# A change to a kernel

A Trainium2 kernel in Tile. Each change is traced through the code before it is run; then its result is given, and at the end why.

## The inputs

From the reference program:

~~~python
D_MODEL = 1024
BATCH = 1
SEQ = 512
DEPTH = 1
CTX_LEN = 256
GRID_W = 64
ROPE_BASE = 10000.0
NORM_EPS = 1e-6
DA_HEADS = 4
DA_QK_DIM = 64
DA_V_DIM = 2 * DA_QK_DIM
DA_WIDTH = DA_HEADS * DA_V_DIM
Q_BLOCK = 128
GLA_HEADS = 4
GLA_K_DIM = 64
GLA_V_DIM = 128
GLA_WIDTH = GLA_HEADS * GLA_V_DIM
GLA_GATE_RANK = 16
GLA_GATE_TAU = 16.0
GLA_CHUNK = 64
MIX_WIDTH = DA_WIDTH + GLA_WIDTH
IN_PROJ_SIZES = (DA_HEADS * 2 * DA_QK_DIM, DA_HEADS * 2 * DA_QK_DIM, DA_WIDTH,
                 GLA_HEADS * GLA_K_DIM, GLA_HEADS * GLA_K_DIM, GLA_WIDTH, GLA_WIDTH,
                 GLA_GATE_RANK, GLA_GATE_RANK)
IN_PROJ_DIM = sum(IN_PROJ_SIZES)
N_GROUPS = 4
EXPERTS_PER_GROUP = 8
N_EXPERTS = N_GROUPS * EXPERTS_PER_GROUP
TOP_K = 2
EXPERT_HIDDEN = 512
DISPATCH_BLOCK = 128
DEPTH_2 = 2
D_FF = 2816
FFN_RES_SCALE = 0.5
A_HEADS = 8
A_HEAD_DIM = 64
A_PATTERNS = ((128, 1), (512, 4), (2048, 16))
A_BLOCK = 128
B_HEADS = 4
B_HEAD_DIM = 128
B_CONV = 4
B_CHUNK = 64
C_GROUPS = 4
def setup_inputs(seed=0):
    out = dict(first_inputs(seed))
    for name, value in second_inputs(seed + 1).items():
        if name != "x":
            out[name + "_2"] = value
    return out
def setup_inputs(seed=0):
    import zlib
    import numpy as np
    out = dict(_drawn_inputs(seed))
    spreads = {}
    factors = {'norm_mix_g': 3.892,
     'da_lambda': 6.947,
     'da_subln_g': 36.155,
     'gla_gate_b': 3.247,
     'gla_norm_g': 8.0,
     'router_group_b': 44.168,
     'router_expert_b': 29.824,
     'odd_conv_b_2': 3.826,
     'odd_d_skip_2': 9.578,
     'norm_ffn_g': 8.0}
    for name, (base, spread) in spreads.items():
        noise = np.random.default_rng([zlib.crc32(name.encode()), seed]).standard_normal(out[name].shape)
        drawn = base * np.exp(spread * noise) if base else spread * noise
        out[name] = jnp.asarray(drawn.astype(out[name].dtype))
    for name, factor in factors.items():
        out[name] = (out[name] * factor).astype(out[name].dtype)
    return out
~~~

## The kernel

This version passes the check below. Parts that the changes do not touch are left out, as marked.

~~~python
from contextlib import ExitStack
import concourse.bass as bass
import concourse.tile as tile
from concourse import mybir
F32 = mybir.dt.float32
F32R = mybir.dt.float32r
I32 = mybir.dt.int32
AF = mybir.ActivationFunctionType
OP = mybir.AluOpType
AX = mybir.AxisListType
PSUM = bass.MemoryType.PSUM
EPS = 1e-6
D = 1024
KD = D // 128
T = 512
NT = T // 128
# ... lines 17 to 41 left out
def weave(*streams):
    live = [[0, n, g] for g, n in streams]
    while live:
        s = min(live, key=lambda s: s[0] / s[1])
        try:
            next(s[2])
            s[0] += 1
        except StopIteration:
            live.remove(s)
def chain(*gens):
    for g in gens:
        yield from g
def drain(gen):
    for _ in gen:
        pass
class Env:
    def __init__(self, ctx, tc, cst, wbufs, whbufs, heap):
# ... lines 59 to 63 left out
        at = (self.nc.sbuf_base + 31) // 32 * 32
        self.nc.alloc_sbuf_tensor("arena", [128, words], F32)
        self.arena = at
# ... lines 67 to 72 stand in the diff
        self.himore = [w0 + i * 2048 for i in range(whbufs // 2)]
        self.nslot = heap
        self.free_at = {i: 0 for i in range(heap)}
        self.clock = 0
# ... lines 77 to 81 left out
        self.banks(mm=range(0, 4), aux=range(4, 8))
# ... lines 83 to 92 left out
    def rare(self, first, last):
        o, e = NCONST[first][0], NCONST[last][1]
        t = self.g("rare", n=(e - o + 511) // 512)
        self.nc.sync.dma_start(t[:, 0:e - o], self.cst_src[:, o:e])
        return t, lambda name: t[:, NCONST[name][0] - o:NCONST[name][1] - o]
# ... lines 98 to 114 stand in the diff
                last = max(self.free_at[i + k] for k in range(n))
                tear = i % min(n, 4) > 0 or n == 1 and i ^ 1 in self.free_at
                age = (zone, last > self.clock - 8, tear, last)
                if best is None or age < best[0]:
                    best = (age, i)
        if best is None and brief and lo:
            return self.g(name, dt, n)
        assert best is not None, (name, n, sorted(self.free_at), [(v[1], v[3]) for v in self.held.values()])
        i = best[1]
        for k in range(n):
            del self.free_at[i + k]
        self.low = min(self.low, len(self.free_at))
# ... lines 127 to 129 left out
    def free(self, *aps):
        self.clock += 1
        for ap in aps:
            _, i, n, _ = self.held.pop(id(ap))
            for k in range(n):
                self.free_at[i + k] = self.clock
    def small(self, shape, name, dt=F32, bufs=2):
        return self.tmp.tile(shape, dt, name=name, bufs=bufs)
# ... lines 138 to 156 left out
        for r0 in range(0, n, 128):
# ... lines 158 to 164 left out
    def banks(self, **sets):
        self.sets = {k: list(v) for k, v in sets.items()}
    def bank(self, which="mm"):
        s = self.sets[which]
        s.append(s.pop(0))
        return self.ps.tile([128, 512], F32, tag=f"b{s[-1]}", name="bank", bufs=1)
    def aux(self):
        return self.bank("aux")
    def split(self, hi, lo, src):
        self.nc.scalar.copy(hi, src)
        self.nc.vector.tensor_tensor(lo, src, hi, op=OP.subtract)
    def more_raw(self, n):
        self.ring = self.himore + self.ring
        self.lend(n)
    def lend(self, n):
        for i in range(n):
            ap = self.g("once", n=4)
            self.once.append((self.held[id(ap)][1] * 512, ap))
    def less_raw(self):
        self.ring = [o for o in self.ring if o not in self.himore]
    def used_w(self, *views):
        for v in views:
            for i, (w, ap) in enumerate(self.lent):
                if w is v:
# ... lines 189 to 201 stand in the diff
        self.nc.sync.dma_start(v, src.rearrange("(k p) f -> p k f", p=128))
        return v, r
    def load_split(self, src, kt, w, pw=None):
        v, lov = self.load_w(src, kt, w)
        pieces = {}
        pw = pw or min(w, 128 if kt == 8 else 512)
        pk = min(kt, 1024 // pw)
        for c in range(0, w, pw):
            for k in range(0, kt, pk):
                kn = min(pk, kt - k)
                cn = min(pw, w - c)
                self.hiring.append(self.hiring.pop(0))
                h = self.place("whi", kn * cn, F32R, self.hiring[-1]).rearrange("p (k f) -> p k f", k=kn)
                self.nc.scalar.copy(h, v[:, k:k + kn, c:c + cn])
                self.nc.vector.tensor_tensor(lov[:, k:k + kn, c:c + cn], v[:, k:k + kn, c:c + cn], h,
                                             op=OP.subtract)
                pieces[k // pk, c // pw] = h
        def at(k, c0, c1):
            c = c0 // pw
            return pieces[k // pk, c][:, k % pk, c0 - c * pw:c1 - c * pw], lov[:, k, c0:c1]
        at.raw = v
        return at
    def mm3(self, out, pairs):
        n = len(pairs)
        for i, (ah, al, bh, bl) in enumerate(pairs):
            self.nc.tensor.matmul(out, ah, bh, start=i == 0, stop=False)
            self.nc.tensor.matmul(out, ah, bl, start=False, stop=False)
            self.nc.tensor.matmul(out, al, bh, start=False, stop=i == n - 1)
    def rstd(self, out, ssum, n, scale=1.0):
        k = 1.0 / (scale * scale)
        self.nc.scalar.activation(out, ssum, AF.Sqrt, bias=self.eps_col(EPS * k), scale=k / n)
        self.nc.vector.reciprocal(out, out)
# ... lines 234 to 246 left out
    def rstd_v(self, out, ssum, n, eps=EPS):
        v = self.small([128, 16], "rqv", bufs=4)[:, :out.shape[1]]
        self.nc.vector.tensor_scalar(v, ssum, 1.0 / n, eps, op0=OP.mult, op1=OP.add)
        self.rsqrt(out, v)
    def eps_col(self, v):
        if v not in self._eps:
            t = self.const.tile([128, 1], F32, name=f"eps{len(self._eps)}")
            self.nc.gpsimd.memset(t, v)
            self._eps[v] = t
        return self._eps[v]
# ... lines 257 to 276 left out
    def sum_squares(self, src, junk, parts=1):
        nc = self.nc
        ss = self.small([128, parts], "n_ss", bufs=4)
# ... lines 280 to 284 left out
    def row_scale(self, ss, n, scale=1.0):
        rs = self.small([128, 1], "n_rs", bufs=4)
# ... lines 287 to 291 left out
    def norm_rows(self, src, gain=None, ss=None, xn=None):
# ... lines 293 to 296 left out
        rs = self.row_scale(ss, D)
# ... lines 298 to 306 left out
    def norm_to_T(self, src, t, gain, xh, xl, ss=None, xn=None):
        xn = self.norm_rows(src, gain, ss, xn)
        xh, xl = (v.rearrange("p (k t) -> p k t", k=KD) for v in (xh, xl))
        tt = slice(t * 128, (t + 1) * 128)
# ... lines 311 to 320 left out
        ss = self.small([128, 2], "n_ss", bufs=4)
# ... lines 322 to 324 left out
        rs = self.row_scale(ss, D, scale)
        ss = self.small([128, 2], "n_ss", bufs=4)
# ... lines 327 to 338 left out
def proj_T(E, w, c0, xh, xl, evac):
    at = E.load_split(w[:, c0:c0 + 256], KD, 256)
    for m in range(2):
        bank = E.bank()
        E.mm3(bank, [at(k, m * 128, m * 128 + 128) + (xh[:, k, :], xl[:, k, :]) for k in range(KD)])
        evac(m, bank)
        yield
def proj_T1(E, w, c0, xh, xl):
    at = E.load_split(w[:, c0:c0 + 128], KD, 128)
    bank = E.bank()
    E.mm3(bank, [at(k, 0, 128) + (xh[:, k, :], xl[:, k, :]) for k in range(KD)])
    return bank
def proj_tok(E, w, c0, xh, xl, evac):
    at = E.load_split(w[:, c0:c0 + 256], KD, 256, pw=256)
    for i in range(NT // 2):
        bank = E.bank()
        for j in range(2):
            tt = slice((2 * i + j) * 128, (2 * i + j + 1) * 128)
            E.mm3(bank[:, j * 256:(j + 1) * 256], [(xh[:, k, tt], xl[:, k, tt]) + at(k, 0, 256) for k in range(KD)])
        evac(i, bank)
        yield
def conv4(E, bank, col, bias=0.0):
    nc = E.nc
    cv, th = E.g("cv"), E.g("th")
    nc.scalar.activation(cv, bank, AF.Identity, scale=col(3), bias=bias)
# ... lines 364 to 369 left out
def silu2(E, out, x):
    E.nc.scalar.activation(out, x, AF.Tanh, scale=0.5)
    E.nc.vector.scalar_tensor_tensor(out, out, 1.0, x, op0=OP.add, op1=OP.mult)
# ... lines 373 to 376 left out
    nc.scalar.activation(t, t, AF.Exp, scale=-1.0)
    nc.scalar.activation(t, t, AF.Ln, bias=E.eps_col(1.0))
# ... lines 379 to 381 left out
        for at, banks in jobs:
# ... lines 383 to 387 left out
        self.E, self.wg, self.wu, self.wd = E, wg, wu, wd
# ... lines 389 to 391 left out
        self.first = self.load(0)
    def product(self, pg, pu, acts, view):
        E, nc = self.E, self.E.nc
# ... lines 395 to 401 left out
        E = self.E
# ... lines 403 to 419 left out
        E, nc = self.E, self.E.nc
# ... lines 421 to 463 left out
    tt = slice(t * 128, (t + 1) * 128)
# ... lines 465 to 470 left out
def blk(t, i):
    return t[:, i * 128:(i + 1) * 128]
def tiles4(t):
    return t.rearrange("p (a b) -> p a b", a=4)
class Even:
    def __init__(self, E, a):
        self.E, self.w, self.wout = E, a["even_w_in"], a["even_w_out"]
        self.a = a
    def preload(self):
        E = self.E
        self.first = [E.load_split(self.w[:, 3592 - 128:3592], KD, 128), E.load_split(self.w[:, 2048:2304], KD, 256)]
    def scalars(self, bank):
        E, nc, a = self.E, self.E.nc, self.a
# ... lines 484 to 486 left out
        raw = E.g("raw")
# ... lines 488 to 501 left out
        nc.vector.tensor_tensor(g, g, alog.unsqueeze(1).to_broadcast(sh), op=OP.mult)
# ... lines 503 to 527 left out
        E = self.E
# ... lines 529 to 539 left out
        E, nc = self.E, self.E.nc
# ... lines 541 to 550 left out
        E, nc = self.E, self.E.nc
        st = {}
        aux = lambda: E.bank(f"B{h % 2}")
# ... lines 554 to 641 left out
        pu, pw = aux(), aux()
# ... lines 643 to 653 left out
        E, nc = self.E, self.E.nc
        ring = [E.g("dring") for i in range(3)]
        cut = lambda i, c: ring[i][:, (c % 2) * 256:(c % 2) * 256 + 256]
        st3 = lambda i, c: cut(i, c).rearrange("p (a b) -> p a b", a=2)
        S = st3(0, 1)
# ... lines 659 to 697 left out
    def gate(self, j):
        E, nc = self.E, self.E.nc
        out = []
        def evac(i, bank):
            z = E.g("zg")
            silu2(E, z, bank)
            nc.gpsimd.tensor_tensor(tiles4(z), tiles4(z), self.hw.unsqueeze(1).to_broadcast([128, 4, 128]), op=OP.mult)
            out.append(z)
        yield from proj_tok(E, self.w, 3072 + j * 256, self.xh, self.xl, evac)
        self.zg = out
    def finish(self, j):
        E, nc = self.E, self.E.nc
# ... lines 710 to 741 left out
        E, nc = self.E, self.E.nc
        out = ([], [], [])
        def evac_to(dst):
            def evac(i, bank):
                t = E.g("qkva")
                nc.scalar.copy(t, bank)
                dst.append(t)
# ... lines 749 to 753 left out
    def attention(self, j):
        E, nc = self.E, self.E.nc
        qa, ka, va = self.qkva.pop(j)
        lnc = self.rare("lnc")
        for m in range(2):
            pts = []
            for e in range(2):
                es = slice(e * 64, e * 64 + 64)
# ... lines 762 to 788 left out
            for jt in range(NT):
                for e in range(2):
                    c0 = (jt % 2) * 256 + (2 * m + e) * 64
# ... lines 792 to 800 left out
    def run(self, x, y, done, preload, before_out):
        E = self.E
# ... lines 803 to 806 left out
        E.nc.gpsimd.tensor_scalar(self.hw, self.hw, 0.5, None, op0=OP.mult)
        out = self.start()
        E.banks(mm=(0, 1), S=(0, 1), T=(2, 3, 4), B=(5, 6, 7), B0=(2, 3, 4), B1=(5, 6, 7))
        self.st, self.qkva = {}, {}
        drain(self.qkv(0, "q", out))
        prep = lambda h, o: self.prep(h, *(o[n, h % 2] for n in "qkv"))
        weave((prep(0, out), 12), (prep(1, out), 12), (self.attn_proj(0), 6))
        nxt = {}
        weave((self.scan(self.pair(0)), 8), (chain(self.qkv(1, "kvq", nxt), self.gate(0)), 8))
# ... lines 816 to 823 stand in the diff
        drain(out_part(E, self.wout, self.o, y, 0, preload, done))
    def pair(self, j):
        return self.st[2 * j], self.st[2 * j + 1]
def out_part(E, w, o, y, part, preload=None, done=None):
    nc = E.nc
    r0 = part * 512
    ch = [E.load_split(w[r0 + k * 128:r0 + (k + 2) * 128, :], 2, D, pw=512) for k in range(0, 4, 2)]
    if preload:
        preload()
    ops = []
    for k in range(4):
        ops.append((E.g("oh", F32R), E.g("ol", F32R)))
        E.split(*ops[k], o[4 * part + k])
        E.free(o[4 * part + k])
    for t in range(NT):
        tt = slice(t * 128, (t + 1) * 128)
# ... lines 840 to 853 left out
class Odd:
    def __init__(self, E, a):
        self.E, self.a, self.w = E, a, a["odd_w_in"]
    def preload(self):
        E = self.E
        self.first = [E.load_split(self.w[:, c:c + 128], KD, 128) for c in (5152 - 128, 4096, 4608)]
    def start(self):
        E = self.E
        x = E.load_split(self.w[:, 2048:2304], KD, 256)
        banks = [[E.bank()] for i in range(3)] + [[E.bank(), E.aux()]]
# ... lines 864 to 866 left out
        drain(self.group_BC(0, self.conv_bank(banks[1][0], 16), self.conv_bank(banks[2][0], 20)))
        drain(self.quad_in(0, banks[3]))
    def scalars(self, bank):
        E, nc, a = self.E, self.E.nc, self.a
# ... lines 871 to 882 left out
        raw = E.g("raw")
# ... lines 884 to 893 left out
        nc.scalar.activation(av, av, AF.Exp, scale=-1.0)
        nc.scalar.activation(av, av, AF.Ln, bias=E.eps_col(1.0))
        nc.vector.scalar_tensor_tensor(self.dt, x, 0.0, av, op0=OP.max, op1=OP.add)
        nc.vector.tensor_tensor(av, self.dt, alog.unsqueeze(1).to_broadcast(sh), op=OP.mult)
# ... lines 898 to 921 left out
        E, nc = self.E, self.E.nc
# ... lines 923 to 939 left out
    def quad_in(self, q, banks=None):
        E, nc = self.E, self.E.nc
# ... lines 942 to 944 left out
        def evac(m, bank):
            i = 2 * q + m
            cv = conv4(E, bank, lambda k: cw[:, k * 24 + i:k * 24 + i + 1], cb[:, i:i + 1])
            p = E.aux()
            for t in range(NT):
                E.transpose(blk(p, t), blk(cv, t))
            for i2 in range(2):
                nc.scalar.copy(xv[i2][:, :, m * 128:(m + 1) * 128],
                               p[:, i2 * 256:i2 * 256 + 256].rearrange("p (a c) -> p a c", a=2))
            E.free(cv)
# ... lines 955 to 967 left out
        E, nc = self.E, self.E.nc
# ... lines 969 to 974 left out
        S = None
# ... lines 976 to 1052 left out
        E, nc = self.E, self.E.nc
        gw = E.g("gw")
        src = self.a["odd_out_norm_w"]
        nc.sync.dma_start(gw, bass.AP(tensor=src.tensor, offset=src.offset + g * 512, ap=[[0, 128], [1, 512]]))
        w = self.a["odd_w_out"]
        ch = [E.load_split(w[g * 512:(g + 1) * 512, c * 512:(c + 1) * 512], 4, 512) for c in range(2)]
# ... lines 1059 to 1088 left out
    def run(self, x, acc, done, preload, before_out):
        E = self.E
        self.xh, self.xl = (t.rearrange("p (k t) -> p k t", k=KD) for t in x)
        self.start()
        E.banks(mm=(0, 1), aux=(2, 3), Q=(4, 5, 6, 7))
# ... lines 1094 to 1111 left out
        E.banks(mm=range(0, 4), aux=range(4, 8))
        before_out()
        drain(self.group_out(3, y, acc, done, preload))
L = 256
LC = L // 128
# ... lines 1117 to 1126 left out
class Mixer1:
    def __init__(self, E, a):
        self.E, self.a, self.w = E, a, a["w_in"]
    def mod_start(self):
        E, nc, a = self.E, self.E.nc, self.a
# ... lines 1132 to 1139 left out
        nc.scalar.activation(self.sT[:, :, 0:2], p[:, 0:16].rearrange("p (a k) -> p k a", a=2), AF.Silu)
        self.bada = E.cols("bada", a["b_ada"].rearrange("a (i p) -> (a i) p", p=128))
        self.gmix = E.cols("gmix", a["norm_mix_g"].rearrange("a (k p) -> (a k) p", p=128))
        self.mc = E.const.tile([128, 48, 2], F32, name="mc")
# ... lines 1144 to 1159 stand in the diff
            src = p.rearrange("p (b j x) -> p j b x", b=4, j=4)[:, :, :, row]
            nc.vector.tensor_tensor(self.mc[:, r * 16:(r + 1) * 16, row].rearrange("p (j b) -> p j b", j=4), src,
                                    self.bada[:, r * 16:(r + 1) * 16].rearrange("p (j b) -> p j b", j=4), op=OP.add)
        if r > 0:
            self.gate_row(m, r, (None, 0, 2)[r])
        E.free(m)
        yield
    def gate_row(self, m, r, j0):
        E, nc = self.E, self.E.nc
        b = E.g("brow")
        src = self.a["b_ada"]
        d = E.dram.tile([2, 512], F32, name=f"gate{r}")
        for i in range(2):
            at = slice(32 * (j0 + i), 32 * (j0 + i) + 1)
# ... lines 1174 to 1179 left out
    def gate(self, r):
        t = self.E.g("gate", n=2)
        d = self.rows[r]
        self.E.nc.sync.dma_start(t, bass.AP(tensor=d.tensor, offset=d.offset, ap=[[0, 128], [1, 1024]]))
        return t
    def inputs_start(self):
        E, nc, a = self.E, self.E.nc, self.a
        self.xh_, self.xl_ = E.new_x()
        self.xh, self.xl = (t.rearrange("p (k t) -> p k t", k=KD) for t in (self.xh_, self.xl_))
        self.ch_, self.cl_ = E.g("ch", F32R, 4), E.g("cl", F32R, 4)
        self.ch, self.cl = (t.rearrange("p (k t) -> p k t", k=KD) for t in (self.ch_, self.cl_))
        self.raw = []
        for src, n in ((a["ctx"][0], LC), (a["x"][0], NT)):
# ... lines 1193 to 1199 left out
            raw = E.g("xraw", n=KD * n // 4)
# ... lines 1201 to 1207 left out
    def inputs_mod(self):
        E, nc = self.E, self.E.nc
        sc = E.const.tile([128, KD, 2], F32, name="msc")
        nc.vector.tensor_scalar(sc, self.mc[:, 8:16, :], 1.0, None, op0=OP.add)
        nc.vector.tensor_tensor(sc, sc, self.gmix.unsqueeze(2).to_broadcast([128, KD, 2]), op=OP.mult)
        for k in range(KD):
            for row, raw, n, xh, xl in ((0, self.raw[1], NT, self.xh, self.xl), (1, self.raw[0], LC, self.ch, self.cl)):
                f = raw[:, k * n * 128:(k + 1) * n * 128]
                scale, bias = sc[:, k, row:row + 1], self.mc[:, k, row:row + 1]
# ... lines 1217 to 1220 left out
    def proj_T(self, c0, ncol, lat, ctx, at=None):
        E = self.E
        at = at or E.load_split(self.w[:, c0:c0 + ncol], KD, ncol)
        for m in range(ncol // 128):
            ms = (m * 128, m * 128 + 128)
            if lat is not None:
                bank = E.bank()
                E.mm3(bank, [at(k, *ms) + (self.xh[:, k, :], self.xl[:, k, :]) for k in range(KD)])
                lat(m, bank)
                yield
            if ctx is not None:
                bank = E.bank()
                E.mm3(bank[:, :L], [at(k, *ms) + (self.ch[:, k, :], self.cl[:, k, :]) for k in range(KD)])
                ctx(m, bank[:, :L])
                yield
    def proj_tok(self, c0, func, ctx):
        E = self.E
        at = E.load_split(self.w[:, c0:c0 + 256], KD, 256, pw=256)
        for i in range(3 if ctx else 2):
            xh, xl = (self.ch, self.cl) if i == 2 else (self.xh, self.xl)
            bank = E.bank()
            for j in range(2):
                t = j if i == 2 else 2 * i + j
                tt = slice(t * 128, (t + 1) * 128)
                E.mm3(bank[:, j * 256:(j + 1) * 256], [(xh[:, k, tt], xl[:, k, tt]) + at(k, 0, 256)
# ... lines 1246 to 1259 stand in the diff
        E, nc, a = self.E, self.E.nc, self.a
        self.w2 = E.g("w2")
        nc.gpsimd.memset(self.w2[96:128, :], 0.0)
        for d in range(2):
            nc.sync.dma_start(self.w2[96 + 16 * d:112 + 16 * d, d * 256:(d + 1) * 256], a["gla_gate_w2"][d])
        self.gb = E.g("gateb")
        src = a["gla_gate_b"]
        nc.sync.dma_start(self.gb, bass.AP(tensor=src.tensor, offset=src.offset, ap=[[0, 128], [1, 512]]))
        self.lr = E.g("lr", n=2)
        yield from self.proj_T(3104 - 128, 128, lambda m, b: nc.scalar.copy(self.lr[:, L:L + T], b),
                               lambda m, b: nc.scalar.copy(self.lr[:, 0:L], b))
        self.kl, self.kc, self.ql = [], E.g("gkc"), []
        yield from self.proj_T(1792, 256, self.copy_to(self.kl, "gk"),
                               lambda m, b: nc.scalar.copy(self.kc[:, m * L:(m + 1) * L], b))
        self.gv = []
        for j in range(2):
            v = []
            yield from self.proj_tok(2048 + j * 256, self.copy_to(v, "gv"), True)
            self.gv.append(v)
    def gla_q(self):
        E, nc = self.E, self.E.nc
        def qevac(m, bank):
            t = E.g("gq")
            nc.scalar.mul(t, bank, 0.125)
            self.ql.append(t)
        yield from self.proj_T(1536, 256, qevac, None)
# ... lines 1286 to 1311 stand in the diff
        gs = self.gates[d]
        aux = lambda: E.bank(f"g{ft}")
        ebl = E.small([128, 12], f"ebl{ft}")
        edge = 63 if d == 0 else 0
        sc = []
        banks = []
        for part, n, t0 in ((0, LC, 0), (1, NT, LC)):
            p = aux()
# ... lines 1320 to 1326 stand in the diff
        kt = E.g("kend", n=2)
        for p, w, part in banks:
            nch = w // 64
            c0 = 0 if part == 0 else 4
            bv = p[:, :w].rearrange("p (c i) -> p c i", i=64)
            nc.vector.tensor_scalar(last[:, c0:c0 + nch], bv[:, :, edge], 1.0 / 16, None, op0=OP.mult)
            ke = E.g("ke")
            kev = ke[:, :w].rearrange("p (c i) -> p c i", i=64)
            nc.vector.scalar_tensor_tensor(kev, bv, -1.0 / 16, last[:, c0:c0 + nch].unsqueeze(2).to_broadcast(
                [128, nch, 64]), op0=OP.mult, op1=OP.add)
            nc.scalar.activation(ke[:, :w], ke[:, :w], AF.Exp)
            src = self.kc[:, ft * L:(ft + 1) * L] if part == 0 else self.kl[ft]
            nc.gpsimd.tensor_tensor(ke[:, :w], ke[:, :w], src, op=OP.mult)
            if part == 1:
# ... lines 1341 to 1353 left out
        for e in range(2):
            es = slice(e * 64, e * 64 + 64)
# ... lines 1356 to 1364 left out
    def gla_states(self, d, ft, kt, ebl, qd, sc, o, aux):
        E, nc = self.E, self.E.nc
        order = list(range(12)) if d == 0 else [3, 2, 1, 0] + list(range(11, 3, -1))
        hs = [E.g("hist") for i in range(2)]
        at = lambda c: blk(hs[c // 4], c % 4)
        gst = E.g("gstate")
        S = blk(gst, 3)
        nc.gpsimd.memset(S, 0.0)
        for i in range(0, 11, 4):
            ps = (aux(), aux())
            steps = range(i, min(i + 4, 11))
            for i2 in steps:
                c = order[i2]
                t, r = c // 2, (c % 2) * 64
                rs = slice(r, r + 64)
                for e in range(2):
                    es = slice(e * 64, e * 64 + 64)
                    nc.tensor.matmul(blk(ps[c % 2], (i2 - i) // 2)[es, :], kt[rs, t * 128 + e * 64:t * 128 + e * 64 + 64],
                                     self.gv_at(t, 2 * ft + e)[rs, :], start=True, stop=True)
            for i2 in steps:
# ... lines 1385 to 1388 left out
                S = Sn
            yield
        E.free(kt, gst)
        for e in range(2):
            es = slice(e * 64, e * 64 + 64)
            p = aux()
            for t in range(NT):
                nc.tensor.matmul(blk(p, t), blk(sc[e], t), self.gv_at(LC + t, 2 * ft + e), start=True, stop=False)
                for r in range(2):
                    rs = slice(r * 64, r * 64 + 64)
                    c = 2 * t + r
                    nc.tensor.matmul(blk(p, t)[rs, :], qd[es, c * 64:c * 64 + 64], at(c)[es, :],
                                     start=False, stop=True)
            if d == 0:
                o[2 * ft + e] = E.g("go")
                nc.scalar.copy(o[2 * ft + e], p)
            else:
                ot = o[2 * ft + e]
                nc.vector.tensor_tensor(ot, ot, p, op=OP.add)
# ... lines 1408 to 1417 stand in the diff
        gcol = self.gcols[:, 1:2]
        for h in range(4):
            ss = E.small([128, 4], "g_ss")
            sq = E.g("sq")
# ... lines 1422 to 1429 stand in the diff
                nc.gpsimd.tensor_tensor(ov, ov, gv, op=OP.mult)
            if h % 2:
                E.free(*self.gr[h // 2])
# ... lines 1433 to 1436 left out
            oh.append(self.scaled_split(p, gcol, "goh"))
            yield
    def scaled_split(self, p, gcol, name):
        E, nc = self.E, self.E.nc
        hi, lo = E.g(name, F32R), E.g(name, F32R)
        nc.scalar.mul(hi, p, gcol)
        nc.vector.scalar_tensor_tensor(lo, p, gcol, hi.bitcast(F32), op0=OP.mult, op1=OP.subtract)
        return hi, lo
    def lam_setup(self):
        E, nc, a = self.E, self.E.nc, self.a
        t = E.g("lam")
        src = a["da_lambda"]
# ... lines 1449 to 1454 left out
        nc.scalar.activation(s[:, 0:2], s[:, 0:2], AF.Exp)
        nc.vector.tensor_tensor(s[:, 2:3], s[:, 1:2], s[:, 0:1], op=OP.subtract)
# ... lines 1457 to 1462 left out
        p = E.aux()
        nc.tensor.transpose(p[:, 0:2], g[:2, 0:128], E.ident[:2, :2])
# ... lines 1465 to 1471 stand in the diff
            x, y = dst(m), E.g("ry")
            nc.vector.stream_shuffle(y, bank, [i ^ 16 for i in range(32)])
            nc.vector.tensor_tensor(x, bank, self.cs[:, 0:T], op=OP.mult)
            nc.gpsimd.tensor_tensor(y, y, self.cs[:, T:2 * T], op=OP.mult)
# ... lines 1476 to 1537 stand in the diff
        o = E.g("do")
        rs = E.small([128, NT, 2], "da_rs")
        for qt in range(NT):
            lat, ctx = (E.bank("S"), E.bank("S")), E.bank("S")
            for m in range(2):
                qh, ql = (blk(u, qt) for u in qm[m])
                E.mm3(lat[m], [(qh, ql, kh[:, 0:T], kl[:, 0:T])])
                E.mm3(ctx[:, m * L:(m + 1) * L], [(qh, ql, kh[:, T:n], kl[:, T:n])])
            yield
            mx = E.small([128, 4], "a_mx", bufs=4)
# ... lines 1548 to 1552 left out
            p = E.g("p", n=3, brief=True)
            den = E.small([128, 4], "a_den", bufs=4)
            for m in range(2):
                for i, src in ((0, lat[m]), (1, ctx[:, m * L:(m + 1) * L])):
                    nc.scalar.activation(p[:, m * n + i * T:m * n + (T, n)[i]], src, AF.Exp, bias=mx[:, m:m + 1],
                                         scale=0.125, accum_out=den[:, 2 * i + m:2 * i + m + 1])
            nc.vector.tensor_tensor(den[:, 0:2], den[:, 0:2], den[:, 2:4], op=OP.add)
            nc.vector.reciprocal(rs[:, qt, :], den[:, 0:2])
            f = E.small([128, 1], "a_f", bufs=4)
            nc.vector.tensor_scalar(f, rs[:, qt, 1:2], den[:, 0:1], self.nlam, op0=OP.mult, op1=OP.mult)
            nc.vector.scalar_tensor_tensor(p[:, 0:n], p[:, n:2 * n], f, p[:, 0:n], op0=OP.mult, op1=OP.add)
# ... lines 1564 to 1578 stand in the diff
        sq = E.g("sq")
        nc.gpsimd.tensor_tensor(sq, o, o, op=OP.mult)
        ss = E.small([128, NT], "d_ss")
        r0s = rs[:, :, 0]
        nc.vector.tensor_reduce(ss, tiles4(sq), axis=AX.X, op=OP.add)
# ... lines 1584 to 1599 stand in the diff
        first = E.load_split(self.w[:, 512:768], KD, 256)
# ... lines 1601 to 1650 stand in the diff
    ONCE = 4
    def __init__(self, E, a, mc, gate):
        self.E, self.a, self.mc, self.gate = E, a, mc, gate
    def bcast_rows(self, name, cols):
        E, nc = self.E, self.E.nc
        p = E.aux()
        for t in range(NT):
            nc.tensor.matmul(blk(p, t), cols[:, t:t + 1].to_broadcast([128, 128]), E.ident, start=True, stop=True)
        r = E.g(name)
        nc.scalar.copy(r, p)
        return r
    def first_hot(self, out, x, mx, n, iota, tag):
        E, nc = self.E, self.E.nc
# ... lines 1664 to 1666 left out
        nc.vector.tensor_tensor(v, x, mx.unsqueeze(2).to_broadcast(sh), op=OP.is_equal)
        nc.vector.tensor_tensor(v, v, iota.unsqueeze(1).to_broadcast(sh), op=OP.mult)
        nc.vector.tensor_reduce(mn, v, axis=AX.X, op=OP.min)
        nc.vector.tensor_tensor(out, v, mn.unsqueeze(2).to_broadcast(sh), op=OP.is_equal)
    def prepare(self, h):
        E, nc, a = self.E, self.E.nc, self.a
        E.zone = 24
# ... lines 1674 to 1684 left out
        for src, c0, n in ((a["router_group_b"], 0, 4), (a["router_expert_b"], 4, 32)):
# ... lines 1686 to 1690 left out
        for t in range(NT):
            xn = E.norm_rows(h[t])
            hi, lo = E.g("mh", F32R, 2), E.g("ml", F32R, 2)
# ... lines 1694 to 1697 left out
            for q in range(2):
# ... lines 1699 to 1702 left out
                for j in range(4):
                    k = 4 * q + j
                    nc.scalar.activation(hT[:, k * 128:(k + 1) * 128], blk(p, j), AF.Identity,
                                         scale=self.A[:, k:k + 1], bias=self.B[:, k:k + 1])
# ... lines 1707 to 1716 left out
        E, nc = self.E, self.E.nc
# ... lines 1718 to 1721 left out
        gm, gs = sm("gm"), sm("gs")
        nc.vector.tensor_reduce(gm, glog, axis=AX.X, op=OP.max)
        ge = sm("ge", 4)
        nc.vector.tensor_tensor(ge, glog, gm.unsqueeze(2).to_broadcast([128, NT, 4]), op=OP.subtract)
        nc.scalar.activation(ge, ge, AF.Exp)
        nc.vector.tensor_reduce(gs, ge, axis=AX.X, op=OP.add)
# ... lines 1728 to 1731 left out
        nc.vector.tensor_tensor(sel, elog, og.unsqueeze(3).to_broadcast([128, NT, 4, 8]), op=OP.mult)
        es = sm("es", 8)
        nc.vector.tensor_reduce(es, sel.rearrange("p t g e -> p t e g"), axis=AX.X, op=OP.add)
        m1, m2 = sm("m1"), sm("m2")
        nc.vector.tensor_reduce(m1, es, axis=AX.X, op=OP.max)
# ... lines 1737 to 2069 left out
~~~

## The check

Each version is built for the chip and then run in the instruction-level simulator with its race detector on. The run must end, and the outputs must be finite and agree with the reference within bounds. A version can fail by a data race, a semaphore race, a deadlock, NaN or inf, wrong values, a read of memory that it has not written, or a refusal by the build. The simulator fills memory that was never written with NaN and refuses most reads of bytes that still belong to an earlier tile. Tile gives a tile its slot at its first write; tiles of one tag take their slots in the order in which the code first writes them, while other ready work may be reordered; a deadlock over slots is found when the kernel is built.

## Change 1, to the kernel above

~~~diff
--- before.py
+++ after.py
@@ -67,6 +67,7 @@
         self.nname = 0
         self.once = []
         self.lent = []
+        self.side = None
         w0 = heap * 512
         self.ring = [w0 + whbufs * 1024 + i * 2048 for i in range(wbufs)]
         self.hiring = [w0 + i * 1024 for i in range(whbufs)]
@@ -98,17 +99,24 @@
     def place(self, name, words, dt, at):
         self.nname += 1
         return self.nc.alloc_sbuf_tensor_at(f"{name}_{self.nname}", [128, words], dt, offset=self.arena + 4 * at).ap()
-    def borrow(self):
-        for i in range(2 * len(self.hiring)):
-            self.free_at[self.nslot + i] = self.clock
+    def borrow(self, n, side):
+        self.away = self.ring[:n]
+        self.side = self.ring[n:n + side]
+        self.ring = self.ring[n + side:]
+        for o in self.away:
+            for i in range(4):
+                self.free_at[o // 512 + i] = self.clock
     def give_back(self):
-        for i in range(2 * len(self.hiring)):
-            del self.free_at[self.nslot + i]
+        for o in self.away:
+            for i in range(4):
+                del self.free_at[o // 512 + i]
+        self.ring += self.away + self.side
+        self.side = None
     def g(self, name, dt=F32, n=1, brief=False):
         best = None
         lo, hi = 0, self.nslot
         if brief and any(i >= self.nslot for i in self.free_at):
-            lo, hi = self.nslot, self.nslot + 2 * len(self.hiring)
+            lo, hi = self.nslot, 1 + max(self.free_at)
         for i in range(lo, hi - n + 1):
             if all(i + k in self.free_at for k in range(n)):
                 zone = (i < self.zone) != (n >= 4)
@@ -189,13 +197,14 @@
                     self.free(ap)
                     del self.lent[i]
                     break
-    def load_w(self, src, kt, w):
+    def load_w(self, src, kt, w, ring=None):
         ap = None
-        if self.once:
+        if self.once and not ring:
             o, ap = self.once.pop(0)
         else:
-            o = self.ring.pop(0)
-            self.ring.append(o)
+            ring = ring or self.ring
+            o = ring.pop(0)
+            ring.append(o)
         v, r = (self.place("raw", kt * w, t, o).rearrange("p (k f) -> p k f", k=kt) for t in (F32, F32R))
         if ap is not None:
             self.lent.append((v, ap))
@@ -816,8 +825,8 @@
         drain(self.finish(0))
         weave((prep(2, nxt), 12), (prep(3, nxt), 12), (chain(self.gate(1), self.attn_proj(1)), 8))
         E.free(*x)
-        weave((self.scan(self.pair(1)), 8), (self.attention(0), 18))
-        weave((self.attention(1), 18), (chain(self.finish(1), out_part(E, self.wout, self.o, y, 1)), 6))
+        weave((self.scan(self.pair(1)), 8), (self.attention(0), 24))
+        weave((self.attention(1), 18), (chain(self.finish(1), out_part(E, self.wout, self.o, y, 1)), 8))
         E.free(rare)
         E.banks(mm=range(0, 4), aux=range(4, 8))
         before_out()
@@ -1144,16 +1153,16 @@
         self.rows = {}
     def mod_round(self, r):
         E, nc = self.E, self.E.nc
-        bank = E.bank()
+        bank = E.bank("M")
         for k in range(KD):
-            w, _ = E.load_w(self.a["w_ada"][k * 128:(k + 1) * 128, r * 2048:(r + 1) * 2048], 1, 2048)
+            w, _ = E.load_w(self.a["w_ada"][k * 128:(k + 1) * 128, r * 2048:(r + 1) * 2048], 1, 2048, E.side)
             for j in range(4):
                 nc.tensor.matmul(bank[32 * j:32 * j + 32, :], self.sT[:, k, :], w[:, 0, j * 512:(j + 1) * 512],
                                  start=k == 0, stop=k == KD - 1)
             yield
         m = E.g("modrow")
         nc.scalar.copy(m, bank)
-        p = E.aux()
+        p = E.bank("M")
         for b in range(4):
             E.transpose(blk(p, b), blk(m, b))
         for row in range(2):
@@ -1246,14 +1255,11 @@
                                                        for k in range(KD)])
             func(i, bank)
             yield
-    def copy_to(self, dst, name, func=None):
+    def copy_to(self, dst, name):
         E = self.E
         def f(i, bank):
             t = E.g(name)
-            if func is None:
-                E.nc.scalar.copy(t[:, :bank.shape[1]], bank)
-            else:
-                E.nc.scalar.activation(t, bank, func)
+            E.nc.scalar.copy(t[:, :bank.shape[1]], bank)
             dst.append(t)
         return f
     def gla_proj(self):
@@ -1286,26 +1292,33 @@
     def gv_at(self, tile, h):
         i, j = (2, tile) if tile < LC else divmod(tile - LC, 2)
         return self.gv[h // 2][i][:, j * 256 + (h % 2) * 128:j * 256 + (h % 2) * 128 + 128]
-    def gla_gates(self, d):
-        E, nc = self.E, self.E.nc
-        gs = []
-        for i in range((LC + NT) // 2):
-            p = E.aux()
-            for j in range(2):
-                t = 2 * i + j
-                nc.tensor.matmul(p[:, j * 256:(j + 1) * 256], self.lr[96:128, t * 128:(t + 1) * 128],
-                                 self.w2[96:128, d * 256:(d + 1) * 256], start=True, stop=True)
-            x, l = E.g("gx"), E.g("gl")
-            nc.vector.tensor_tensor(x.rearrange("p (a f) -> p a f", a=2), p.rearrange("p (a f) -> p a f", a=2),
-                                    self.gb[:, d * 256:(d + 1) * 256].unsqueeze(1).to_broadcast([128, 2, 256]), op=OP.add)
-            nc.scalar.activation(l, x, AF.Abs)
-            nc.scalar.activation(l, l, AF.Exp, scale=-1.0)
-            nc.scalar.activation(l, l, AF.Ln, bias=E.eps_col(1.0))
-            nc.vector.scalar_tensor_tensor(x, x, 0.0, l, op0=OP.min, op1=OP.subtract)
-            E.free(l)
-            gs.append(x)
-            yield
-        self.gates[d] = gs
+    def gla_gates(self):
+        E, nc = self.E, self.E.nc
+        np_ = (LC + NT) // 2
+        x = [E.g("gx", n=np_) for d in range(2)]
+        l = E.g("gl", n=2 * np_)
+        for d in range(2):
+            for i in range(np_):
+                p = E.aux()
+                for j in range(2):
+                    t = 2 * i + j
+                    nc.tensor.matmul(p[:, j * 256:(j + 1) * 256], self.lr[96:128, t * 128:(t + 1) * 128],
+                                     self.w2[96:128, d * 256:(d + 1) * 256], start=True, stop=True)
+                xi = x[d][:, i * 512:i * 512 + 512]
+                li = l[:, (d * np_ + i) * 512:(d * np_ + i + 1) * 512]
+                nc.vector.tensor_tensor(xi.rearrange("p (a f) -> p a f", a=2), p.rearrange("p (a f) -> p a f", a=2),
+                                        self.gb[:, d * 256:(d + 1) * 256].unsqueeze(1).to_broadcast([128, 2, 256]),
+                                        op=OP.add)
+                nc.vector.scalar_tensor_tensor(li, xi, -1.0, xi, op0=OP.mult, op1=OP.min)
+                yield
+        nc.scalar.activation(l, l, AF.Exp)
+        nc.scalar.activation(l, l, AF.Ln, bias=E.eps_col(1.0))
+        for d in range(2):
+            nc.vector.scalar_tensor_tensor(x[d], x[d], 0.0, l[:, d * np_ * 512:(d + 1) * np_ * 512], op0=OP.min,
+                                           op1=OP.subtract)
+        E.free(l, self.lr, self.w2, self.gb)
+        self.gates = x
+        yield
     def gla_chain(self, d, ft, o):
         E, nc = self.E, self.E.nc
         tri = E.c("bup" if d == 0 else "blo")
@@ -1320,7 +1333,7 @@
             for t in range(n):
                 tt = t0 + t
                 c0 = (tt % 2) * 256 + ft * 128
-                nc.tensor.matmul(blk(p, t), gs[tt // 2][:, c0:c0 + 128], tri, start=True, stop=True)
+                nc.tensor.matmul(blk(p, t), gs[:, (tt // 2) * 512 + c0:(tt // 2) * 512 + c0 + 128], tri, start=True, stop=True)
             banks.append((p, n * 128, part))
         yield
         last = E.small([128, 12], f"blast{ft}")
@@ -1408,10 +1421,14 @@
             yield
         E.free(qd, *hs, *sc)
     def gla_r(self):
+        E = self.E
         self.gr = []
         for j in range(2):
             z = []
-            yield from self.proj_tok(2560 + j * 256, self.copy_to(z, "gr", AF.Silu), False)
+            def evac(i, bank):
+                z.append(E.g("gr"))
+                silu2(E, z[-1], bank)
+            yield from self.proj_tok(2560 + j * 256, evac, False)
             self.gr.append(z)
     def gla_finish(self, o, oh):
         E, nc, a = self.E, self.E.nc, self.a
@@ -1422,8 +1439,9 @@
             nc.gpsimd.tensor_tensor(sq, o[h], o[h], op=OP.mult)
             nc.vector.tensor_reduce(ss, tiles4(sq), axis=AX.X, op=OP.add)
             E.free(sq)
-            E.rstd(ss, ss, 128)
-            nc.vector.tensor_tensor(tiles4(o[h]), tiles4(o[h]), ss.unsqueeze(2).to_broadcast([128, 4, 128]), op=OP.mult)
+            rs = E.small([128, 4], "g_rs")
+            E.rstd_v(rs, ss, 128)
+            nc.vector.tensor_tensor(tiles4(o[h]), tiles4(o[h]), rs.unsqueeze(2).to_broadcast([128, 4, 128]), op=OP.mult)
             for i in range(2):
                 ov = o[h][:, i * 256:(i + 1) * 256].rearrange("p (a f) -> p a f", a=2)
                 gv = self.gr[h // 2][i].rearrange("p (a f) -> p a f", a=2)[:, :, (h % 2) * 128:(h % 2) * 128 + 128]
@@ -1465,7 +1483,7 @@
         E.free(g)
         self.gcols = E.const.tile([128, 2], F32, name="gcols")
         nc.vector.tensor_scalar(self.gcols[:, 0:1], p[:, 0:1], 0.8, None, op0=OP.mult)
-        nc.vector.tensor_copy(self.gcols[:, 1:2], p[:, 1:2])
+        nc.vector.tensor_scalar(self.gcols[:, 1:2], p[:, 1:2], 0.5, None, op0=OP.mult)
     def rope(self, dst):
         E, nc = self.E, self.E.nc
         def f(m, bank):
@@ -1476,62 +1494,48 @@
             nc.gpsimd.tensor_tensor(x, x, y, op=OP.add)
             E.free(y)
         return f
-    def da_kv(self, first):
-        E, nc = self.E, self.E.nc
-        self.cs = E.g("cs", n=2)
-        nc.sync.dma_start(self.cs, self.a["rope"])
-        self.dk, self.dv = [], []
-        for j in range(2):
-            kk = E.g("dk", n=3)
-            self.dk.append(kk)
-            yield from self.proj_T(512 + j * 256, 256, self.rope(lambda m: kk[:, m * (T + L):m * (T + L) + T]),
-                                   lambda m, b: nc.scalar.copy(kk[:, m * (T + L) + T:(m + 1) * (T + L)], b),
-                                   None if j else first)
-            if j == 0:
-                E.used_w(first.raw)
-        for j in range(2):
-            v = []
-            yield from self.proj_tok(1024 + j * 256, self.copy_to(v, "dv"), True)
-            self.dv.append(v)
-    def da_q(self):
-        self.dq = []
-        for j in range(2):
-            q = [self.E.g("dq") for h in range(2)]
-            self.dq += q
-            yield from self.proj_T(j * 256, 256, self.rope(lambda m: q[m]), None)
-        self.E.free(self.cs)
+    def da_proj(self, j, first=None):
+        E, nc = self.E, self.E.nc
+        kk = E.g("dk", n=3)
+        self.dk[j] = kk
+        yield from self.proj_T(512 + j * 256, 256, self.rope(lambda m: kk[:, m * (T + L):m * (T + L) + T]),
+                               lambda m, b: nc.scalar.copy(kk[:, m * (T + L) + T:(m + 1) * (T + L)], b), first)
+        if first:
+            E.used_w(first.raw)
+        q = [E.g("dq") for h in range(2)]
+        self.dq[j] = q
+        yield from self.proj_T(j * 256, 256, self.rope(lambda m: q[m]), None)
+        self.dv[j] = []
+        yield from self.proj_tok(1024 + j * 256, self.copy_to(self.dv[j], "dv"), True)
     def dv_at(self, tile, h):
         i, j = (2, tile) if tile < LC else divmod(tile - LC, 2)
         return self.dv[h // 2][i][:, j * 256 + (h % 2) * 128:j * 256 + (h % 2) * 128 + 128]
     def da_start(self):
         E, nc = self.E, self.E.nc
-        zero = E.g("zero", brief=True)
+        zero = E.g("zero")
         nc.gpsimd.memset(zero, 0.0)
-        self.qm = [[E.g("qm", F32R, brief=True) for part in range(2)] for m in range(2)]
+        self.qm = [[E.g("qm", F32R) for part in range(2)] for m in range(2)]
         for m in range(2):
             for u in self.qm[m]:
                 o = slice(64 - m * 64, 128 - m * 64)
                 nc.gpsimd.tensor_copy(u[o, :], zero[o, :])
         E.free(zero)
-    def da(self, out):
+    def da(self, j, out):
         E = self.E
-        self.da_start()
-        for h in range(4):
+        for h in (2 * j, 2 * j + 1):
             yield from self.da_head(h, out)
-            E.free(self.dq[h])
-            if h % 2:
-                E.free(self.dk[h // 2], *self.dv[h // 2])
-        E.free(*[u for m in self.qm for u in m])
+            E.free(self.dq[j][h % 2])
+        E.free(self.dk[j], *self.dv[j])
     def da_head(self, h, out):
         E, nc = self.E, self.E.nc
         n = T + L
-        qm = self.qm
+        qm, q = self.qm, self.dq[h // 2][h % 2]
         for m in range(2):
             es = slice(m * 64, m * 64 + 64)
-            nc.scalar.copy(qm[m][0][es, :], self.dq[h][es, :])
-            nc.vector.tensor_tensor(qm[m][1][es, :], self.dq[h][es, :], qm[m][0][es, :].bitcast(F32), op=OP.subtract)
+            nc.scalar.copy(qm[m][0][es, :], q[es, :])
+            nc.vector.tensor_tensor(qm[m][1][es, :], q[es, :], qm[m][0][es, :].bitcast(F32), op=OP.subtract)
         kr = self.dk[h // 2][:, (h % 2) * n:(h % 2 + 1) * n]
-        kk = E.g("khl", F32R, 3, brief=True)
+        kk = E.g("khl", F32R, 3)
         kh, kl = kk[:, 0:n], kk[:, n:2 * n]
         nc.scalar.copy(kh, kr)
         nc.gpsimd.tensor_tensor(kl, kr, kh.bitcast(F32), op=OP.subtract)
@@ -1564,15 +1568,14 @@
             t0, t1 = E.bank("T"), E.bank("T")
             for t in range(6):
                 E.transpose(blk(t0, t) if t < 4 else blk(t1, t - 4), blk(p, t))
-            E.free(p)
-            at = E.g("at", n=2, brief=True)
+            at = p[:, n:2 * n]
             nc.scalar.copy(at[:, 0:512], t0)
             nc.scalar.copy(at[:, 512:768], t1[:, 0:256])
             yield
             po = blk(t1, 2)
             for t in range(6):
                 nc.tensor.matmul(po, blk(at, t), self.dv_at((t + LC) % 6, h), start=t == 0, stop=t == 5)
-            E.free(at)
+            E.free(p)
             nc.vector.tensor_copy(blk(o, qt), po)
             yield
         E.free(kk)
@@ -1584,16 +1587,40 @@
         E.free(sq)
         nc.vector.tensor_tensor(ss, ss, r0s, op=OP.mult)
         nc.vector.tensor_tensor(ss, ss, r0s, op=OP.mult)
-        E.rstd(ss, ss, 128)
-        nc.vector.tensor_tensor(ss, ss, r0s, op=OP.mult)
+        r = E.small([128, NT], "d_r")
+        E.rstd_v(r, ss, 128)
+        nc.vector.tensor_tensor(ss, r, r0s, op=OP.mult)
         nc.vector.tensor_tensor(tiles4(o), tiles4(o), ss.unsqueeze(2).to_broadcast([128, 4, 128]), op=OP.mult)
         p = E.bank("T")
         for t in range(NT):
             E.transpose(blk(p, t), blk(o, t))
         E.free(o)
         out.append(self.scaled_split(p, self.gcols[:, 0:1], "doh"))
+    def out_part(self, ops, part, gt, h):
+        E, nc = self.E, self.E.nc
+        w = self.a["w_out"]
+        r0 = part * 512
+        ch = [E.load_split(w[r0 + k * 128:r0 + (k + 2) * 128, :], 2, D, pw=512) for k in range(0, 4, 2)]
+        for t in range(NT):
+            tt = slice(t * 128, (t + 1) * 128)
+            if part == 0:
+                h.append(E.g("h", n=2))
+                nc.sync.dma_start(h[t], self.a["x"][0][tt, :])
+            for c in range(2):
+                cs = slice(c * 512, c * 512 + 512)
+                p = E.bank()
+                E.mm3(p, [(hi[:, tt], lo[:, tt]) + ch[k // 2](k % 2, c * 512, c * 512 + 512)
+                          for k, (hi, lo) in enumerate(ops)])
+                y = E.g("y")
+                nc.vector.tensor_tensor(y, p, gt[:, cs], op=OP.mult)
+                nc.gpsimd.tensor_tensor(h[t][:, cs], h[t][:, cs], y, op=OP.add)
+                E.free(y)
+                yield
+        for u in ops:
+            E.free(*u)
     def run(self):
         E, nc, a = self.E, self.E.nc, self.a
+        E.banks(mm=range(0, 4), aux=range(4, 7), M=(7,))
         self.mod_start()
         self.inputs_start()
         E.lend(1)
@@ -1601,50 +1628,35 @@
         drain(self.mod_round(0))
         self.inputs_mod()
         self.lam_setup()
-        self.gates = {}
-        o, doh, goh = [None] * 4, [], []
-        drain(self.da_kv(first))
-        drain(self.da_q())
-        E.banks(mm=(0, 1), S=(2, 3, 4, 5, 0, 1), T=(6, 7), aux=(6, 7))
-        drain(self.da(doh))
-        drain(self.gla_proj())
-        E.free(self.ch_, self.cl_)
-        drain(self.gla_q())
-        drain(self.gla_r())
+        self.dk, self.dq, self.dv = {}, {}, {}
+        o, doh, goh, h = [None] * 4, [], [], []
+        self.cs = E.g("cs", n=2)
+        nc.sync.dma_start(self.cs, self.a["rope"])
+        drain(self.da_proj(0, first))
+        self.da_start()
+        E.borrow(2, 1)
+        E.banks(mm=(0, 1), S=(2, 3, 4), T=(5, 6), aux=(5, 6), M=(7,))
+        weave((self.da(0, doh), 26), (self.da_proj(1), 9), (self.mod_round(1), 9))
+        E.free(self.cs)
+        weave((self.da(1, doh), 26), (self.gla_proj(), 12), (self.mod_round(2), 9))
+        E.free(self.ch_, self.cl_, *[u for m in self.qm for u in m])
+        E.give_back()
+        E.banks(mm=(6, 7), aux=(0, 1, 2, 3, 4, 5))
+        weave((self.gla_gates(), 7), (chain(self.gla_q(), self.gla_r()), 6))
         E.free(self.xh_, self.xl_)
         E.banks(mm=(6, 7), aux=(6, 7), g0=(0, 1, 2), g1=(3, 4, 5))
-        weave((self.gla_gates(0), 3), (self.gla_gates(1), 3), (self.mod_round(1), 9))
-        E.free(self.lr, self.w2, self.gb)
-        weave((self.gla_chain(0, 0, o), 10), (self.gla_chain(0, 1, o), 10), (self.mod_round(2), 9))
+        gt = self.gate(1)
+        weave((self.gla_chain(0, 0, o), 10), (self.gla_chain(0, 1, o), 10), (self.out_part(doh, 0, gt, h), 16))
         weave((self.gla_chain(1, 0, o), 10), (self.gla_chain(1, 1, o), 10))
-        E.free(*self.kl, self.kc, *self.ql, *self.gates[0], *self.gates[1])
+        E.free(*self.kl, self.kc, *self.ql, *self.gates)
         for v in self.gv:
             E.free(*v)
         E.banks(mm=range(0, 4), aux=range(4, 8))
         drain(self.gla_finish(o, goh))
-        gt = self.gate(1)
         self.gt2 = self.gate(2)
-        w = a["w_out"]
-        ch = [E.load_split(w[k * 128:(k + 2) * 128, :], 2, D, pw=512) for k in range(0, 8, 2)]
-        x1 = []
-        for t in range(NT):
-            tt = slice(t * 128, (t + 1) * 128)
-            h = E.g("h", n=2)
-            nc.sync.dma_start(h, a["x"][0][tt, :])
-            ops = [(hi[:, tt], lo[:, tt]) for hi, lo in doh + goh]
-            for c in range(2):
-                cs = slice(c * 512, c * 512 + 512)
-                p = E.bank()
-                E.mm3(p, [ops[k] + ch[k // 2](k % 2, c * 512, c * 512 + 512) for k in range(8)])
-                y = E.g("y")
-                nc.vector.tensor_tensor(y, p, gt[:, cs], op=OP.mult)
-                nc.gpsimd.tensor_tensor(h[:, cs], h[:, cs], y, op=OP.add)
-                E.free(y)
-            x1.append(h)
-        for u in doh + goh:
-            E.free(*u)
+        drain(self.out_part(goh, 1, gt, h))
         E.free(gt)
-        return x1
+        return h
 NG, EG, NE, EH = 4, 8, 32, 512
 CAP = 64
 class Moe:
~~~

### Trace

1. Hunks in order.
- `Env`: `side`; `borrow(n, side)` lends ring buffers (4 slots each) instead of the hi buffers; `give_back` undoes it; `g` takes its upper bound from `free_at`; `load_w` gets a `ring` argument.
- `Even.run`: two weave weights.
- `mod_round`: PSUM set "M", raw loads from `E.side`.
- `copy_to` loses `func`; `gla_gates` handles both directions, with `gx` 3 slots twice and `gl` 6 slots; `gla_chain` indexes one wide `gs`.
- `gla_r` uses `silu2`; `gcols[:, 1:2]` is scaled by 0.5; `gla_finish` and `da_head` use `rstd_v` into new `g_rs`, `d_r`.
- `da_proj(j)` replaces `da_kv` and `da_q`; `at` becomes the upper half of `p`; `out_part` is split in two; `run` is rewoven with new bank sets.

2. Lending. `away = ring[:2]`, `side = ring[2:3]`, the rest stays in `ring`. Ring addresses are `w0 + whbufs*1024 + i*2048` with `w0 = heap*512`, so `o // 512` is exact and lies at or above `nslot`. Each buffer adds 4 slots, 8 in all. Only `p` is now brief: 3 slots, which fit inside either buffer even if rotation made the two non-adjacent. Non-brief calls search `0..nslot`, so nothing else lands there. With all lent slots held, `any(...)` is false and the call becomes an ordinary one.

3. Can `give_back` meet a held slot? Each `p` is taken in a `qt` trip and ends at `E.free(p)`; both `da` generators are exhausted by `weave` before `E.give_back()`. All eight keys exist, so `del` succeeds. `wbufs` is not printed; the code needs at least 4 for `self.ring` to stay non-empty. Callers of the old `borrow()` in left-out lines cannot be checked either.

4. `load_w` with `side`: `o = ring.pop(0); ring.append(o)` mutates the same list, one buffer reused for each k. Trip k=1 overwrites what trip k=0's four matmuls read; the DMA follows those matmuls in program order on overlapping bytes, so Tile orders the write after the reads. In `mod_round(0)`, `E.side` is None and the old path is taken. With one remaining ring buffer, each `load_split` in `da_proj` or `gla_proj` follows the last matmul of the previous one within a single generator: slower, no cycle.

5. `at = p[:, n:2 * n]` with n = 768: `p` has 3*512 = 1536 words, so the view is 768 columns, and `at[:, 512:768]` ends at 1536. Does it clobber live data? The last use of the upper half is `scalar_tensor_tensor(p[:, 0:n], p[:, n:2 * n], f, ...)`, before the copies. The six transposes read columns 0 to 768 only. `E.free(p)` moved after the `po` matmuls. Vector read before scalar write is a same-tile dependency that Tile waits on.

6. PSUM, first two weaves: mm=(0,1), S=(2,3,4), T=(5,6), M=(7,). One `qt` takes three S banks; trip 1 takes the same three, whose last readers, the Exp activations, were already emitted in trip 0. `t0, t1` take both T banks; `po` lies in columns 256:384 of `t1`, read before the next T request. `da_proj` and `gla_proj` use only mm. No two woven generators share a tag across a yield, which closes the slot-cycle question here.

7. M has one bank. In `mod_round`, `nc.scalar.copy(m, bank)` reads the accumulator before `p = E.bank("M")` is first written, so the second tile waits for an already emitted reader. M is defined at the start of `run`, before `mod_round(0)`, and remains through `mod_round(2)`. Third weave: gates on 0..5, projections on 6,7. Fourth: g0=(0,1,2), g1=(3,4,5), `out_part` on 6,7. Disjoint again.

8. Gates. `li = min(-x, x) = -|x|`; Exp then `Ln(l + 1)`; `x = min(x, 0) - l`, the same log-sigmoid. Indices: d=1, i=2 writes `l` columns 5*512..3072, exactly 6 slots; `x[d]` covers 1536. All six pieces are written before the wide activations. In `gla_chain`, tt=5, ft=1: 2*512 + 256 + 128 = 1408, plus 128 = 1536, in range. Seven yields; both directions exist before the chains start. `lr`, `w2`, `gb` are freed after their last readers.

9. `gla_r`: `silu2` gives (tanh(x/2)+1)*x = 2*silu(x), with one PSUM input on VectorE, which is legal. Normalisation precedes this product, so the factor 2 survives to `scaled_split`, where `gcols[:, 1:2]` carries 0.5. The late-bound `z` is appended to only while its own `yield from` runs.

10. `rstd_v(rs, ss, 128)`: mean plus EPS then `rsqrt`, four columns of a 16-wide `rqv`. Output and input are separate tiles. In `da_head`, `ss` holds sum times r0s squared, and `r * r0s` is the old scale. The body of `rsqrt` is left out.

11. Lifetimes. `cs` is loaded before `da_proj(0)` and freed after `da_proj(1)` finishes. `ch_`/`cl_` are freed after `gla_proj`, the last ctx user; `gla_q` and `gla_r` use only `xh`, which is freed after them. `qm` halves are zeroed once and each head overwrites only its own half. `da` frees each `dq` once, then `dk`, `dv`. `gt` reads `rows[1]` after `mod_round(1)`.

12. `out_part`: part 0 makes `h[t]` by DMA and adds heads 0..3 with w_out rows 0..511; part 1 adds `goh` with rows 512..1023. Each group has its own start and stop. `h` is 4 tiles of 2 slots, returned as before. `doh` and `goh` are freed once each.

13. Space. Rough live slots: first weave about 52; second about 62 (x 16, ctx 8, gv 6, doh up to 8, qm 4 and others); fourth about 56 with `h` now early. `heap` is not printed, so the total cannot be formed; the contiguous 6-slot `gl` is the sharpest demand. In `Even`, the new weights alter only interleaving, and the attention and scan bodies are partly left out.

14. Weighing. No printed line gives a race, an unwritten read or a value change. The riskiest new access is `at` over the upper half of `p` in lent ring bytes; it is closed by the preceding `scalar_tensor_tensor` and by `E.free(p)` after the `po` matmuls. The residual risk is the heap assert or a left-out caller, which would be a build refusal. The forecast is that the version should pass.

Verdict before the run: it passes the check (chance of passing: 75 in 100).

### Result

The version passed the check.

## Why change 1 passed

A near version read memory that it had not written, or went out of bounds:

~~~text
RuntimeError: Attempt to read data for sbuf tensor raw_72_758 (id: 102) accessed memory that's potentially conflicting with
  - raw_83_950 (line 100, 
~~~

From that version to this one:

~~~diff
--- before.py
+++ after.py
@@ -68,4 +68,5 @@
         self.once = []
         self.lent = []
+        self.side = None
         w0 = heap * 512
         self.ring = [w0 + whbufs * 1024 + i * 2048 for i in range(wbufs)]
@@ -99,7 +100,8 @@
         self.nname += 1
         return self.nc.alloc_sbuf_tensor_at(f"{name}_{self.nname}", [128, words], dt, offset=self.arena + 4 * at).ap()
-    def borrow(self, n):
+    def borrow(self, n, side):
         self.away = self.ring[:n]
-        self.ring = self.ring[n:]
+        self.side = self.ring[n:n + side]
+        self.ring = self.ring[n + side:]
         for o in self.away:
             for i in range(4):
@@ -109,5 +111,6 @@
             for i in range(4):
                 del self.free_at[o // 512 + i]
-        self.ring += self.away
+        self.ring += self.away + self.side
+        self.side = None
     def g(self, name, dt=F32, n=1, brief=False):
         best = None
@@ -195,11 +198,12 @@
                     del self.lent[i]
                     break
-    def load_w(self, src, kt, w):
+    def load_w(self, src, kt, w, ring=None):
         ap = None
-        if self.once:
+        if self.once and not ring:
             o, ap = self.once.pop(0)
         else:
-            o = self.ring.pop(0)
-            self.ring.append(o)
+            ring = ring or self.ring
+            o = ring.pop(0)
+            ring.append(o)
         v, r = (self.place("raw", kt * w, t, o).rearrange("p (k f) -> p k f", k=kt) for t in (F32, F32R))
         if ap is not None:
@@ -1152,5 +1156,5 @@
         bank = E.bank("M")
         for k in range(KD):
-            w, _ = E.load_w(self.a["w_ada"][k * 128:(k + 1) * 128, r * 2048:(r + 1) * 2048], 1, 2048)
+            w, _ = E.load_w(self.a["w_ada"][k * 128:(k + 1) * 128, r * 2048:(r + 1) * 2048], 1, 2048, E.side)
             for j in range(4):
                 nc.tensor.matmul(bank[32 * j:32 * j + 32, :], self.sT[:, k, :], w[:, 0, j * 512:(j + 1) * 512],
@@ -1631,5 +1635,5 @@
         drain(self.da_proj(0, first))
         self.da_start()
-        E.borrow(2)
+        E.borrow(2, 1)
         E.banks(mm=(0, 1), S=(2, 3, 4), T=(5, 6), aux=(5, 6), M=(7,))
         weave((self.da(0, doh), 26), (self.da_proj(1), 9), (self.mod_round(1), 9))
~~~

The weakest place is the raw-weight ring under the new weaves. `load_split` in `da_proj` and `gla_proj` returns `at`, which hands out slices of `lov`, a view of a raw buffer that `mm3` reads after further yields, while `mod_round` fetches a raw buffer on each of its eight trips. In the kernel before the change, the woven `mod_round(1)` and `mod_round(2)` ran beside `gla_gates` and `gla_chain`, which load no weights in the printed lines.

In the near version both streams popped `self.ring`, already shortened by `borrow(2)`. A `mod_round` load could take the buffer of a weight that `da_proj` or `gla_proj` still had to read. The message fits: a read of `raw_72_758` finds its bytes taken by `raw_83_950`. Which load owns each name is not printed, so that assignment is likely, not shown.

Here `self.side = self.ring[n:n + side]` takes one buffer out of the ring, and `mod_round` passes `E.side`. `load_w` then rotates only that list, and each load's four matmuls are emitted before the next load. The other stream keeps `self.ring` to itself, and `give_back` follows both weaves. The deciding rule, that bytes written through a newer tensor may not be read through the older tensor, comes from the stated check and the message; the rotation is in the code.

On a chip. No chip run of this version is shown, and a pass in the simulator leaves that open.

The trace in hindsight. The forecast was right. Step 4 decided it: it showed that `side` is one buffer safely reused for each k, and that the remaining ring serves a "single generator". It did not say what happens when two woven generators rotate one ring, which is the near version's fault, and step 14 ranked `at` as the riskiest access instead. "With one remaining ring buffer" in step 4 is a guess, since `wbufs` is not printed. Step 13's slot counts are estimates against an unprinted `heap`; step 10 rests on the left-out body of `rsqrt`; step 3 leaves other `borrow` callers open. The pass settles these doubts for the simulator: space sufficed, no caller broke, and values agreed.

To carry over. When generators are woven and more than one loads from a rotating buffer list that places tensors by address, check whether one stream's loads can take a buffer whose view another stream still reads after a yield. Look for a separate list per stream.
